# A change to a kernel

A Trainium2 kernel in Tile. Each change is traced through the code before it is run; then its result is given, and at the end why.

## The inputs

From the reference program:

~~~python
D_MODEL = 1024
BATCH = 1
SEQ = 512
DEPTH = 2
GRID_W = 64
CTX_LEN = 256
N_MIXERS = 3
D_FF = 4 * D_MODEL
NORM_EPS = 1e-6
ROPE_BASE = 10000.0
A_HEADS = 8
A_DQK = D_MODEL // (2 * A_HEADS)
A_DV = D_MODEL // A_HEADS
A_CHUNK = 128
A_IN = 2 * A_HEADS * A_DQK + A_HEADS * A_DV + D_MODEL + 4 * A_HEADS
SWA_HEADS = 16
SWA_KV_HEADS = 4
SWA_DH = D_MODEL // SWA_HEADS
SWA_GROUP = SWA_HEADS // SWA_KV_HEADS
WINDOW = 128
SWA_BLOCK = WINDOW
SWA_IN = (SWA_HEADS + 2 * SWA_KV_HEADS) * SWA_DH
DIFF_HEADS = 8
DIFF_DH = D_MODEL // (2 * DIFF_HEADS)
DIFF_DV = 2 * DIFF_DH
DIFF_BLOCK = 128
DIFF_IN = 4 * DIFF_HEADS * DIFF_DH + DIFF_HEADS * DIFF_DV
N_MLSTM = (DEPTH + N_MIXERS - 1) // N_MIXERS
N_SWA = (DEPTH + N_MIXERS - 2) // N_MIXERS
N_DIFF = (DEPTH + N_MIXERS - 3) // N_MIXERS
kernel_name = "hybrid_mlstm_swa_diffattn_prefix_trunk"
F32 = jnp.float32
_drawn_inputs = setup_inputs
def setup_inputs(seed: int = 0) -> dict:
    key = jax.random.key(seed)
    ks = jax.random.split(key, 25)
    D = D_MODEL
    def nrm(k, shape, scale):
        return jax.random.normal(k, shape, F32) * scale
    forget_bias = jnp.linspace(3.0, 6.0, A_HEADS, dtype=F32)
    zeros_h = jnp.zeros((A_HEADS,), F32)
    gate_base = jnp.stack([zeros_h, forget_bias, zeros_h, forget_bias])
    return {
        "x": nrm(ks[0], (BATCH, SEQ, D), 1.0),
        "c": nrm(ks[1], (BATCH, D), 1.0),
        "ctx": nrm(ks[2], (BATCH, CTX_LEN, D), 1.0),
        "c_ctx": nrm(ks[3], (D,), 1.0),
        "ada_w": nrm(ks[4], (DEPTH, D, 6 * D), 0.5 * D ** -0.5),
        "ada_b": nrm(ks[5], (DEPTH, 6 * D), 0.02),
        "norm_mix": 1.0 + nrm(ks[6], (DEPTH, D), 0.02),
        "norm_ffn": 1.0 + nrm(ks[7], (DEPTH, D), 0.02),
        "ffn_w1": nrm(ks[8], (DEPTH, D, D_FF), D ** -0.5),
        "ffn_w2": nrm(ks[9], (DEPTH, D_FF, D), D_FF ** -0.5),
        "mlstm_w_in": nrm(ks[10], (N_MLSTM, D, A_IN), D ** -0.5),
        "mlstm_gate_b": gate_base + nrm(ks[11], (N_MLSTM, 4, A_HEADS), 0.1),
        "mlstm_head_norm": 1.0 + nrm(ks[12], (N_MLSTM, A_HEADS * A_DV), 0.02),
        "mlstm_w_out": nrm(ks[13], (N_MLSTM, A_HEADS * A_DV, D), (A_HEADS * A_DV) ** -0.5),
        "swa_w_in": nrm(ks[14], (N_SWA, D, SWA_IN), D ** -0.5),
        "swa_sink": nrm(ks[15], (N_SWA, SWA_HEADS), 0.5),
        "swa_w_out": nrm(ks[16], (N_SWA, SWA_HEADS * SWA_DH, D), (SWA_HEADS * SWA_DH) ** -0.5),
        "diff_w_in": nrm(ks[17], (N_DIFF, D, DIFF_IN), D ** -0.5),
        "diff_lambda_q1": nrm(ks[18], (N_DIFF, DIFF_DH), 0.1),
        "diff_lambda_k1": nrm(ks[19], (N_DIFF, DIFF_DH), 0.1),
        "diff_lambda_q2": nrm(ks[20], (N_DIFF, DIFF_DH), 0.1),
        "diff_lambda_k2": nrm(ks[21], (N_DIFF, DIFF_DH), 0.1),
        "diff_head_norm": 1.0 + nrm(ks[22], (N_DIFF, DIFF_HEADS * DIFF_DV), 0.02),
        "diff_w_out": nrm(ks[23], (N_DIFF, DIFF_HEADS * DIFF_DV, D), (DIFF_HEADS * DIFF_DV) ** -0.5),
        "final_norm": 1.0 + nrm(ks[24], (D,), 0.02),
    }
def setup_inputs(seed=0):
    import zlib
    import numpy as np
    out = dict(_drawn_inputs(seed))
    spreads = {}
    factors = {'norm_mix': 5.888,
     'norm_ffn': 4.474,
     'mlstm_head_norm': 8.0,
     'swa_sink': 8.0,
     'final_norm': 2.856}
    for name, (base, spread) in spreads.items():
        noise = np.random.default_rng([zlib.crc32(name.encode()), seed]).standard_normal(out[name].shape)
        drawn = base * np.exp(spread * noise) if base else spread * noise
        out[name] = jnp.asarray(drawn.astype(out[name].dtype))
    for name, factor in factors.items():
        out[name] = (out[name] * factor).astype(out[name].dtype)
    return out
~~~

## The kernel

This version passes the check below. Parts that the changes do not touch are left out, as marked.

~~~python
from contextlib import ExitStack
from itertools import chain
import numpy as np
import concourse.bass as bass
import concourse.tile as tile
from concourse import mybir
F32 = mybir.dt.float32
F32R = mybir.dt.float32r
BF16 = mybir.dt.bfloat16
AF = mybir.ActivationFunctionType
ALU = mybir.AluOpType
AX = mybir.AxisListType
# ... lines 13 to 15 left out
P = 128
D = 1024
KT = D // P
NL = 512
NCX = 256
T = NL + NCX
NCH = T // P
# ... lines 23 to 30 left out
NEG = -1e30
# ... lines 32 to 45 left out
class Trunk:
# ... lines 47 to 75 left out
        mm = self.matmul
        mm(out=out, lhsT=ah, rhs=bh, start=start, stop=False)
        mm(out=out, lhsT=ah, rhs=bl, start=False, stop=False)
        mm(out=out, lhsT=al, rhs=bh, start=False, stop=stop)
# ... lines 80 to 82 left out
    def dense_steps(self, order, srcs, xs, evac, eng=None, kts=range(KT)):
        w, cols = {}, 0
        for m, g in order:
# ... lines 86 to 94 left out
            ps = self.mm.tile([P, 512], F32, name="mm", tag="mm")
            for i, kt in enumerate(kts):
# ... lines 97 to 106 left out
    def setup(self):
        nc, tc, ctx, a = self.nc, self.tc, self.ctx, self.a
        self.base = ctx.enter_context(tc.tile_pool(name="base", bufs=1))
# ... lines 110 to 112 left out
        base = self.base
        cst = a["cst"]
        self.ident = base.tile([P, P], F32, name="ident")
        self.identr = base.tile([P, P], F32R, name="identr")
        self.ones = base.tile([P, 1], F32, name="ones")
        nc.vector.memset(self.ones, 1.0)
        self.eps = base.tile([P, 1], F32, name="eps")
        nc.vector.memset(self.eps, EPS)
        sm = base.tile([P, C_CS - C_CC], F32, name="sm")
        nc.sync.dma_start(out=sm, in_=cst[:, C_CC:C_CS])
        nc.scalar.dma_start(out=self.ident, in_=cst[:, C_ID:C_ID + P])
        nc.vector.tensor_copy(out=self.identr, in_=self.ident)
# ... lines 125 to 127 left out
        self.hn2 = base.tile([P, HA], F32, name="hn2")
# ... lines 129 to 133 left out
        sg = base.tile([P, 2 * KT], F32, name="sg")
        nc.scalar.activation(out=sg, in_=cc, func=AF.Tanh, scale=0.5)
        self.cond = base.tile([P, KT, 32], F32, name="cond")
# ... lines 137 to 141 left out
        self.ab1 = base.tile([P, KT], F32, name="ab1")
        nc.vector.tensor_scalar(out=self.ab1, in0=self.ab[:, KT:2 * KT], scalar1=1.0, scalar2=None, op0=ALU.add)
        self.mod = [base.tile([P, 48, 2], F32, name=f"mod{i}") for i in range(2)]
        self.amix = [base.tile([P, KT, 2], F32, name=f"amix{i}") for i in range(2)]
        self.affn = [base.tile([P, KT, 2], F32, name=f"affn{i}") for i in range(2)]
    def hl(self, kt):
        return self.base.tile([P, NL], F32, name=f"hL{kt}", tag=f"hL{kt}")
    def hc(self, kt):
        return self.base.tile([P, NCX], F32, name=f"hC{kt}", tag=f"hC{kt}")
    def new_u(self, lat=True, cx=True):
        b = self.base
# ... lines 153 to 190 left out
    def scale_vec(self, out, layer, mod, nrm, nv=2):
        self.nc.vector.scalar_tensor_tensor(
            out=out[:, :, 0:nv], in0=self.mod[layer][:, mod * 8:mod * 8 + 8, 0:nv], scalar=1.0,
            in1=self.nrm[:, nrm, :].unsqueeze(2).broadcast_to([P, KT, nv]), op0=ALU.add, op1=ALU.mult)
    def cond_rows(self):
        nc = self.nc
        self.crow = self.adap.tile([P, 2, D], F32, name="crow", tag="crow", bufs=1)
        nc.sync.dma_start(out=self.crow, in_=self.a["ccr"].unsqueeze(0).broadcast_to([P, 2, D]))
    def cond_silu(self):
        nc, keep = self.nc, self.tc.keep_in_program_order
        for v in range(2):
            t = self.ring.tile([P, D], F32, name="raw", tag="raw", bufs=self.nraw)
            keep(nc.scalar.activation(out=t, in_=self.crow[:, v, :], func=AF.Tanh, scale=0.5))
# ... lines 204 to 210 left out
    def ada_step(self):
# ... lines 212 to 214 left out
        layer, j, both, ch = self.ada_todo.pop(0)
        nv = 2 if both else 1
        w = self.ring.tile([P, D], F32, name="raw", tag="raw", bufs=self.nraw)
        nc.sync.dma_start(out=w, in_=self.a["ada1"][ch])
# ... lines 219 to 223 left out
        if j % 8 == 7:
            m = self.mod[layer][:, j - 7:j + 1, 0:nv]
            at = layer * 48 + j
            nc.vector.tensor_tensor(out=m, in0=m, in1=self.ab[:, at - 7:at + 1].unsqueeze(2).broadcast_to([P, 8, nv]),
# ... lines 228 to 251 left out
    def norm_rc(self, st, g, keep=lambda i: i):
        nc = self.nc
        nb = st[g][0].shape[-1] // P
        ps = self.at.tile([P, 512], F32, name="at", tag="at")
        for j in range(nb):
            for i, acc in enumerate(st[g]):
# ... lines 258 to 262 left out
        nc.gpsimd.tensor_tensor(out=rc, in0=rs, in1=self.mhalf[:, 0:1].broadcast_to([P, nb]), op=ALU.pow)
        return rc
    def norm_bc(self, rc, keep=lambda i: i):
        nc = self.nc
        nb = rc.shape[-1]
        bc = self.at.tile([P, 512], F32, name="at", tag="at")
        for j in range(nb):
            keep(nc.tensor.transpose(out=bc[:, j * P:(j + 1) * P], in_=rc[:, j:j + 1].broadcast_to([P, P]),
                                     identity=self.ident))
        return bc[:, :nb * P]
    def norm_u(self, bc, h, A, B, out_hi, out_lo):
# ... lines 274 to 276 left out
        nc.vector.scalar_tensor_tensor(out=t, in0=h, scalar=A, in1=bc, op0=ALU.mult, op1=ALU.mult)
        nc.scalar.activation(out=out_hi, in_=t, func=AF.Identity, bias=B)
        nc.vector.scalar_tensor_tensor(out=out_lo, in0=t, scalar=B, in1=out_hi.bitcast(F32),
                                       op0=ALU.add, op1=ALU.subtract)
    def norm_group(self, st, g, hs, A, sh_mod, layer, v, u, bc=None):
        if bc is None:
            bc = self.norm_rstd(st, g)
        for kt in range(KT):
            hi, lo = self.xs(u)[g](kt)
            self.norm_u(bc, hs[kt], A[:, kt, v:v + 1], self.mod[layer][:, sh_mod * 8 + kt, v:v + 1], hi, lo)
    def layer0_mix(self):
# ... lines 288 to 291 left out
        self.mm = self.ctx_mm.enter_context(tc.tile_pool(name="mm", bufs=3, space=PSUM, reuse_waits="tile"))
        self.at = self.ctx_mm.enter_context(tc.tile_pool(name="at", bufs=5, space=PSUM, reuse_waits="tile"))
# ... lines 294 to 316 left out
        def parts(i, k0, k1):
# ... lines 318 to 321 left out
            keep(nc.scalar.activation(out=hi, in_=src, func=AF.Copy, scale=f))
            keep(nc.vector.scalar_tensor_tensor(out=lo, in0=src, scalar=f, in1=hi.bitcast(F32), op0=ALU.mult,
                                                op1=ALU.subtract))
# ... lines 325 to 362 left out
        def scaled(i):
# ... lines 364 to 367 left out
            for x, v, hi, lo in ((hC, 1, zc[:, 0, :NCX], zc[:, 1, :NCX]), (hL, 0, *zl)):
                am = self.amix[0][:, i, v:v + 1]
                keep(nc.scalar.activation(out=hi, in_=x[i], func=AF.Copy, scale=am))
                keep(nc.vector.scalar_tensor_tensor(out=lo, in0=x[i], scalar=am, in1=hi.bitcast(F32), op0=ALU.mult,
                                                    op1=ALU.subtract))
                if v:
                    keep(nc.vector.tensor_tensor(out=zc[:, 1, NCX:], in0=sh, in1=zc[:, 0, NCX:].bitcast(F32),
                                                 op=ALU.subtract))
            zx[i] = {"C": (zc[:, 0], zc[:, 1]), "L": zl}
        def modulate(i, groups="CL"):
            for g in groups:
# ... lines 379 to 384 left out
                nc.vector.scalar_tensor_tensor(out=lo, in0=hs[i], scalar=sh, in1=hi.bitcast(F32), op0=ALU.add,
                                               op1=ALU.subtract)
# ... lines 387 to 441 left out
        ps = sums()
# ... lines 443 to 449 left out
        for g, j0, n in (("C", 4, 2), ("L", 0, 4)):
            bc = self.norm_bc(rc[:, j0:j0 + n], keep)
            keep((nc.scalar.copy if g == "L" else nc.vector.tensor_copy)(out=rb[g], in_=bc))
        del bc
# ... lines 454 to 478 left out
        for g in "CL":
# ... lines 480 to 482 left out
            nc.scalar.activation(out=az, in_=az, func=AF.Exp, scale=-1.0)
            tmp["az", g] = az
        for g in "CL":
            f, az = tmp[0, g][64:104], tmp["az", g]
            nc.scalar.activation(out=az, in_=az, func=AF.Ln, bias=1.0)
            nc.vector.scalar_tensor_tensor(out=f, in0=f, scalar=0.0, in1=az, op0=ALU.min, op1=ALU.subtract)
# ... lines 489 to 496 left out
        with tc.tile_pool(name="ml", bufs=1, reuse_waits="tile") as ml:
            self.ml = ml
# ... lines 499 to 525 left out
            with tc.tile_pool(name="mc", bufs=1, reuse_waits="tile") as mc:
# ... lines 527 to 529 left out
                for p in range(4):
                    core = self.core(p, qkv)
                    if p < 3:
                        qkv = self.new_qkv()
                        fill = chain(so, self.ogate(p + 1, xs), self.qk_steps(p + 1, qkv, xs),
                                     self.v_steps(p + 1, qkv[2], rows))
                        so = ()
                    else:
                        self.ada_cap = (0, 40)
                        fill = self.out_early(yu)
                    for i, n in enumerate(core):
                        self.pin = p + i == 0
                        for _ in range(n):
                            next(fill, None)
                    self.pin = False
                    for _ in fill:
# ... lines 546 to 549 left out
    def split_y0(self, yu, heads):
# ... lines 551 to 553 left out
        b = self.base
        for h in heads:
# ... lines 556 to 558 left out
            for y, hi, lo in ((yc, c[:, 0, :], c[:, 1, :]), (yl, *l)):
                nc.scalar.activation(out=hi, in_=y, func=AF.Copy, scale=self.hn2[:, h:h + 1])
                nc.vector.scalar_tensor_tensor(out=lo, in0=y, scalar=self.hn2[:, h:h + 1], in1=hi.bitcast(F32),
                                               op0=ALU.mult, op1=ALU.subtract)
            self.hL[h], self.hC[h] = self.hl(h), self.hc(h)
            nc.sync.dma_start(out=self.hC[h], in_=a["xT"][h, :, NL:T])
            nc.sync.dma_start(out=self.hL[h], in_=a["xT"][h, :, 0:NL])
    def out_add(self, m, g, ps):
        v = 1 if g == "C" else 0
        h = (self.hC if g == "C" else self.hL)[m]
        self.nc.vector.scalar_tensor_tensor(out=h, in0=ps, scalar=self.mod[0][:, 16 + m, v:v + 1], in1=h,
                                            op0=ALU.mult, op1=ALU.add)
        return h
    def out_early(self, yu):
        a = self.a
        self.split_y0(yu, range(4))
        yield
        yield
        while self.late:
            self.late.pop(0)()
            yield
        self.split_y0(yu, (4, 5))
        xs = self.xs(yu)
        yield from self.dense_steps([(m, g) for m in range(6) for g in "LC"], None, xs,
                                    self.out_add, kts=range(6))
    def out_late(self, yu):
        nc, a = self.nc, self.a
        xs = self.xs(yu)
        self.st = {}
        self.open_ff0()
        ps = {}
        w = {m: self.unit(a["wout"][m, :, 0:6 * P]) for m in (6, 7)}
        self.begun, self.plan = [], [lambda m=m: self.unit(a["w1"][0, m]) for m in range(4)]
        def begin(m, g):
            pool, tag = (self.mm, "mm") if g == "L" else (self.at, "at")
            t = ps[m, g] = pool.tile([P, 512], F32, name="mm", tag=tag)[:, :NCX if g == "C" else NL]
            for kt in range(6):
                sl = slice(kt * P, (kt + 1) * P)
                self.mm3(t, w[m][0][:, sl], w[m][1][:, sl], *xs[g](kt), kt == 0, False)
        begin(6, "L")
        begin(6, "C")
        begin(7, "C")
        self.split_y0(yu, (6, 7))
        wl = [self.unit(a["wout"][4 * i:4 * i + 4, :, 6 * P:]) for i in (1, 0)][::-1]
        self.feed()
        self.ada_until(0, 4)
        self.scale_vec(self.affn[0], 0, 4, 2)
        for g in "CL":
            if g == "L":
                begin(7, "L")
                self.feed()
            for n, m in enumerate((6, 7, 0, 1, 2, 3, 4, 5)):
                t = ps.get((m, g))
                new = t is None
                if new:
                    pool, tag = (self.at, "at") if n % 2 else (self.mm, "mm")
                    t = pool.tile([P, 512], F32, name="mm", tag=tag)[:, :NCX if g == "C" else NL]
                for i in range(2):
                    sl = slice((m % 4 * 2 + i) * P, (m % 4 * 2 + i + 1) * P)
                    self.mm3(t, wl[m // 4][0][:, sl], wl[m // 4][1][:, sl], *xs[g](6 + i), new and i == 0, i == 1)
                x = self.out_add(m, g, t)
                if g == "C":
                    self.norm_add(self.st, g, n, x, nc.vector if n > 5 else None)
                else:
                    self.norm_add(self.st, "DL"[n < 4], n % 4, x, nc.vector if n > 3 else None)
                    if n == 7:
                        s0, s1 = self.st["L"][0], self.st["D"][0]
                        nc.vector.tensor_tensor(out=s0, in0=s0, in1=s1, op=ALU.add)
                if g == "L" and n < 2:
                    hooks[n]()
            hooks = self.norm_hooks(g)
        return hooks
    def norm_hooks(self, g):
        x, st = [], self.st
        def whole():
            if g == "C":
                self.u0 = {"C": self.new_u(lat=False)["C"]}
            else:
                self.u0["L"] = self.new_u(cx=False)["L"]
            self.norm_whole(g, int(g == "C"), x[0])
        return [lambda: x.append(self.norm_rc(st, g, self.tc.keep_in_program_order)), whole]
    def gates(self, gc, gl):
# ... lines 641 to 653 stand in the diff
        tok2 = ml.tile([P, NCH, 40], F32, name="tok2")
        self.esel, self.ast, self.cst, self.tok1, self.tok2 = esel, ast, cst, tok1, tok2
        nc.gpsimd.memset(ast.bitcast(F32), 0.0)
        nc.gpsimd.memset(cst.bitcast(F32), 0.0)
        FW, BW = slice(0, 8), slice(32, 40)
        R = slice(0, 40)
        with tc.tile_pool(name="gt", bufs=1, reuse_waits="tile") as gt:
            gi = gt.tile([40, T], F32, name="gi")
            gz = gt.tile([40, T], F32, name="gz")
            m = gt.tile([40, T], F32, name="m")
            b = gt.tile([40, T], F32, name="b")
            aa = gt.tile([40, T], F32, name="aa")
            t1 = gt.tile([104, T], F32, name="t1")
            t2, rst = gi, t1[0:40]
            ef = gt.tile([104, 16], F32, name="ef")
            ae = gt.tile([40, NCH], F32, name="ae")
            m0 = gt.tile([40, NCH], F32, name="m0")
            nc.scalar.dma_start(out=ef, in_=a["cst"][0:104, C_ESEL:C_ESEL + 16])
            nc.vector.tensor_copy(out=esel, in_=ef)
            for t in (t1, m, b, ae, m0):
                nc.gpsimd.memset(t, 0.0)
            nc.scalar.dma_start(out=rst, in_=a["cst"][0:40, C_RST:C_RST + T])
            for sl, t in ((slice(NL, T), gc), (slice(0, NL), gl)):
                nc.scalar.copy(out=gi[:, sl], in_=t[0:40])
                nc.scalar.copy(out=gz[:, sl], in_=t[64:104])
            lf, li = gz, gi
            scan = nc.vector.tensor_tensor_scan
            scan(b[FW], rst[FW], lf[FW], 0.0, op0=ALU.mult, op1=ALU.add)
            scan(b[BW][:, ::-1], rst[BW][:, ::-1], lf[BW][:, ::-1], 0.0, op0=ALU.mult, op1=ALU.add)
            scan(m[FW, NL:T], lf[FW, NL:T], li[FW, NL:T], 0.0, op0=ALU.add, op1=ALU.max)
            scan(m[FW, 0:NL], lf[FW, 0:NL], li[FW, 0:NL], m[FW, T - 1:T], op0=ALU.add, op1=ALU.max)
            scan(m[BW][:, ::-1], lf[BW][:, ::-1], li[BW][:, ::-1], 0.0, op0=ALU.add, op1=ALU.max)
            nc.vector.tensor_tensor(out=aa, in0=b, in1=m, op=ALU.subtract)
            nc.vector.tensor_tensor(out=t1[R], in0=li, in1=b, op=ALU.subtract)
            yield
            keep = tc.keep_in_program_order
            cp = nc.vector.tensor_copy
            cp(out=ae[FW], in_=aa[FW, P - 1::P])
            cp(out=ae[BW], in_=aa[BW, 0::P])
            cp(out=m0[FW, 5:6], in_=m[FW, 5 * P - 1:5 * P])
            cp(out=m0[FW, 0:1], in_=m[FW, T - 1:T])
            cp(out=m0[FW, 1:4], in_=m[FW, P - 1:3 * P:P])
            cp(out=m0[BW, 0:5], in_=m[BW, P::P])
            def ch(t):
                return t.rearrange("r (c t) -> r c t", t=P)
            def bc(t):
                return t.unsqueeze(2).broadcast_to([40, NCH, P])
            cp(out=ast[R], in_=aa)
            nc.gpsimd.tensor_tensor(out=ast[64:104], in0=aa, in1=ast[R].bitcast(F32), op=ALU.subtract)
            az = b
            nc.vector.tensor_tensor(out=ch(az), in0=ch(aa), in1=bc(m0), op=ALU.add)
            keep(nc.scalar.activation(out=az, in_=az, func=AF.Exp))
            cp(out=cst[R], in_=az)
            nc.vector.tensor_tensor(out=cst[64:104], in0=az, in1=cst[R].bitcast(F32), op=ALU.subtract)
            nc.vector.tensor_tensor(out=ch(aa), in0=ch(t1[R]), in1=bc(ae), op=ALU.add)
            keep(nc.scalar.activation(out=t1[64:104], in_=aa, func=AF.Exp))
            keep(nc.scalar.activation(out=t2, in_=m, func=AF.Exp, scale=-1.0))
            yield
            for c0, n in ((0, 4), (4, 2)):
                ps = self.at.tile([P, 512], F32, name="at", tag="at")
                for i in range(n):
                    nc.tensor.transpose(out=ps[:, i * 104:(i + 1) * 104], in_=t1[:, (c0 + i) * P:(c0 + i + 1) * P],
                                        identity=ident[:104, :104])
                nc.scalar.copy(out=tok1[:, c0:c0 + n, :], in_=ps[:, :n * 104].rearrange("p (c r) -> p c r", r=104))
            ps = self.at.tile([P, 512], F32, name="at", tag="at")
            for i in range(NCH):
                nc.tensor.transpose(out=ps[:, i * 40:(i + 1) * 40], in_=t2[:, i * P:(i + 1) * P],
                                    identity=ident[:40, :40])
            nc.scalar.copy(out=tok2, in_=ps[:, :NCH * 40].rearrange("p (c r) -> p c r", r=40))
    def new_qkv(self):
        ml = self.ml
        q, k = [ml.tile([P, T], F32, name=n, tag=n, bufs=2) for n in "qk"]
        v = ml.tile([P, NCH, 2, VW], F32, name="v", tag="v", bufs=2)
        self.nc.gpsimd.memset(v[:, :, :, 128:129], 1.0)
        return q, k, v
    def qk_steps(self, p, r, xs):
        def evac(m, g, ps):
            sl = slice(0, NL) if g == "L" else slice(NL, T)
            self.nc.scalar.activation(out=r[m][:, sl], in_=ps, func=AF.Copy, scale=DQK ** -0.5 if m else 1.0)
        return self.dense_steps([(0, "C"), (0, "L"), (1, "C"), (1, "L")], None, xs, evac)
    def v_steps(self, p, v, rows, w=None):
        w = w or [self.take() for i in range(2)]
        for j in (4, 5, 0, 1, 2, 3):
            pool, tag = (self.at, "at") if p == 0 and j in (1, 4, 5) else (self.mm, "mm")
            ps = pool.tile([P, 512], F32, name="mm", tag=tag)
            for kt in range(KT):
                xh, xl = rows(kt, j)
                hi, lo = w[kt // 4]
                sl = slice((kt % 4) * 256, (kt % 4 + 1) * 256)
                self.mm3(ps[:, :256], xh, xl, hi[:, sl], lo[:, sl], kt == 0, kt == KT - 1)
                if kt == 3:
                    yield
            self.nc.scalar.copy(out=v[:, j, :, 0:128], in_=ps[:, :256].rearrange("p (h e) -> p h e", e=128))
            if p and j in (4, 5, 0):
                self.ada_step()
            yield
    def ogate(self, p, xs, eng=None):
        nc = self.nc
        if p == 0:
            self.y0 = {}
        for hh in range(2):
            self.y0[2 * p + hh] = None
        def evac(m, g, ps):
            h = 2 * p + m
            if not self.y0[h]:
                self.y0[h] = self.hl(h), self.hc(h)
            nc.scalar.activation(out=self.y0[h][0 if g == "L" else 1], in_=ps, func=AF.Tanh, scale=0.5)
        return self.dense_steps([(0, "L"), (0, "C"), (1, "L"), (1, "C")], None, xs, evac, eng)
    def new_es(self, p):
        self.es = self.ml.tile([104, 2, P], F32R, name="es", tag="es", bufs=2)
        self.nc.gpsimd.tensor_copy(out=self.es.rearrange("r d (h e) -> r d h e", e=64),
                                   in_=self.esel.rearrange("r (d c) -> r d c", d=2)[:, :, 2 * p:2 * p + 2].unsqueeze(3)
                                   .broadcast_to([104, 2, 2, 64]))
    def core(self, p, qkv):
        nc, mc, at = self.nc, self.mc, self.at
        q, k, v = qkv
        mm = nc.tensor.matmul
        W3 = 3 * P
        es = self.es
        dec = [mc.tile([P, NCH], F32, name=f"dec{d}", tag=f"dec{d}") for d in range(2)]
        qs = [mc.tile([P, T], F32, name=f"qs{d}", tag=f"qs{d}") for d in range(2)]
        def carry(g, d):
            gs = slice(g * W3, (g + 1) * W3)
            ps = at.tile([P, 512], F32, name="at", tag="at")
            mm(out=ps[:, :W3], lhsT=es[:, d, :], rhs=self.cst[:, gs], start=True, stop=True)
            off = P - 1 if d == 0 else 0
            nc.scalar.copy(out=dec[d][:, 3 * g:3 * g + 3], in_=ps[:, off:W3:P])
            nc.vector.tensor_tensor(out=qs[d][:, gs], in0=q[:, gs], in1=ps[:, :W3], op=ALU.mult)
        kp = mc.tile([P, 2, NCH, P], F32, name="kp", tag="kp")
        for g in (1, 0):
            ps = at.tile([P, 512], F32, name="at", tag="at")
            for i in range(3):
                j = 3 * g + i
                nc.tensor.transpose(out=ps[:, i * P:(i + 1) * P], in_=k[:, j * P:(j + 1) * P], identity=self.ident)
            for d in range(2):
                c = 64 + 32 * d + 2 * p
                nc.vector.tensor_tensor(
                    out=kp[:, d, 3 * g:3 * g + 3, :].rearrange("p c (h e) -> p c h e", h=2),
                    in0=ps[:, :W3].rearrange("p (c h e) -> p c h e", c=3, h=2),
                    in1=self.tok1[:, 3 * g:3 * g + 3, c:c + 2].unsqueeze(3).broadcast_to([P, 3, 2, 64]), op=ALU.mult)
        for g in (1, 0):
            for d in range(2):
                carry(g, d)
        yield 1
        HP = [slice(64 * hh, 64 * hh + 64) for hh in range(2)]
        pw, ss_ = {}, {}
        def scores(g):
            s = ss_[g] = [at.tile([P, 512], F32, name="at", tag="at") for _ in range(2)]
            for i in range(3):
                cs = slice((3 * g + i) * P, (3 * g + i + 1) * P)
                for hh in range(2):
                    mm(out=s[hh][:, i * P:(i + 1) * P], lhsT=k[HP[hh], cs], rhs=q[HP[hh], cs], start=True, stop=True)
        def weights(g, d, hh):
            h = 2 * p + hh
# ... lines 808 to 821 stand in the diff
        between = [[lambda: scores(0), lambda: weights(0, 0, 0)],
                   [lambda d=d, hh=hh: weights(0, d, hh) for d, hh in ((0, 1), (1, 0), (1, 1))]]
        for part, todo in zip((range(3), range(3, 5)), between):
            kv = [at.tile([P, 512], F32, name="at", tag="at") for _ in range(2)]
            for n, i in enumerate(part):
                for d in range(2):
                    j = seqs[d][i]
                    for h in range(2):
                        mm(out=kv[d][64 * h:64 * h + 64, n * VW:(n + 1) * VW], lhsT=kp[:, d, j, 64 * h:64 * h + 64],
                           rhs=v[:, j, h, :], start=True, stop=True)
            for n, i in enumerate(part):
                for d in range(2):
                    j, src = seqs[d][i], kv[d][:, n * VW:(n + 1) * VW]
                    if i == 0:
                        nc.scalar.copy(out=C[:, 0, d, :], in_=src)
                    else:
                        nc.vector.scalar_tensor_tensor(out=C[:, i, d, :], in0=C[:, i - 1, d, :],
                                                       scalar=dec[d][:, j:j + 1], in1=src, op0=ALU.mult, op1=ALU.add)
            for f in todo:
                f()
                yield 1
                if self.late and p < 3:
                    self.late.pop(0)()
                    yield 1
        for g in range(2):
            if g:
                scores(1)
                if p < 3:
                    self.new_es(p + 1)
                for d in range(2):
                    for hh in range(2):
                        weights(1, d, hh)
                        yield 2
            rr = [mc.tile([P, 2, 3], F32, name="rr", tag="rr", bufs=4) for _ in range(2)]
            hs = [None, None]
            os = [[at.tile([P, 512], F32, name="at", tag="at") for _ in range(2)] for d in range(2)]
            for d in range(2):
                started = False
                for i in range(3):
                    j = 3 * g + i
                    n = seqs[d].index(j)
                    if n:
                        ob = slice(i * VW, (i + 1) * VW)
                        for hh in range(2):
                            mm(out=os[d][hh][:, ob], lhsT=qs[d][HP[hh], j * P:(j + 1) * P], rhs=C[HP[hh], n - 1, d, :],
                               start=not started, stop=False)
                        started = True
            for d in range(2):
                o = os[d]
                for hh in range(2):
                    for i in range(3):
                        mm(out=o[hh][:, i * VW:(i + 1) * VW], lhsT=pw[g, d, hh][:, i, :], rhs=v[:, 3 * g + i, hh, :],
                           start=False, stop=i == 2)
                for hh in range(2):
                    r = rr[hh][:, d, :]
                    ov = o[hh][:, :3 * VW].rearrange("p (c e) -> p c e", e=VW)
                    nc.vector.scalar_tensor_tensor(out=r, in0=ov[:, :, 128], scalar=-1.0,
                                                   in1=self.tok2[:, 3 * g:3 * g + 3, 32 * d + 2 * p + hh],
                                                   op0=ALU.mult, op1=ALU.max)
                    nc.vector.tensor_tensor(out=r, in0=ov[:, :, 128], in1=r, op=ALU.max)
                    nc.vector.reciprocal(out=r, in_=r)
                    if d == 0:
                        hs[hh] = mc.tile([P, 3, P], F32, name="hs", tag="hs", bufs=2)
                        nc.vector.tensor_tensor(out=hs[hh], in0=ov[:, :, 0:128],
                                                in1=r.unsqueeze(2).broadcast_to([P, 3, P]), op=ALU.mult)
                        continue
                    hb = mc.tile([P, 3, P], F32, name="hb", tag="hb", bufs=2)
                    for i in range(3):
                        nc.scalar.activation(out=hb[:, i, :], in_=ov[:, i, 0:128], func=AF.Copy, scale=r[:, i:i + 1])
                    nc.gpsimd.tensor_tensor(out=hs[hh], in0=hs[hh], in1=hb, op=ALU.add)
                    ss = mc.tile([P, 3], F32, name="ss", tag="ss", bufs=2)
                    for i in range(3):
                        nc.scalar.activation(out=hb[:, i, :], in_=hs[hh][:, i, :], func=AF.Square, accum_out=ss[:, i:i + 1])
                    nc.vector.tensor_scalar(out=ss, in0=ss, scalar1=1.0 / P, scalar2=EPS, op0=ALU.mult, op1=ALU.add)
                    nc.gpsimd.tensor_tensor(out=ss, in0=ss, in1=self.mhalf[:, 0:3], op=ALU.pow)
                    hn = mc.tile([P, 3, P], F32, name="hn", tag="hn", bufs=4)
                    nc.gpsimd.tensor_tensor(out=hn, in0=hs[hh], in1=ss.unsqueeze(2).broadcast_to([P, 3, P]), op=ALU.mult)
                    self.late.append(lambda h=2 * p + hh, g=g, hn=hn: self.finish(h, g, hn))
                yield 3
    def finish(self, h, g, hn):
        nc = self.nc
        W3 = 3 * P
        yl, yc = self.y0[h]
        ps = self.at.tile([P, 512], F32, name="at", tag="at")
        for i in range(3):
            nc.tensor.transpose(out=ps[:, i * P:(i + 1) * P], in_=hn[:, i, :], identity=self.ident)
        for y, lo, hi in (((yl[:, :W3], 0, W3),) if g == 0 else ((yl[:, W3:NL], 0, P), (yc, P, W3))):
            nc.vector.scalar_tensor_tensor(out=y, in0=y, scalar=1.0, in1=ps[:, lo:hi], op0=ALU.add, op1=ALU.mult)
    def split(self, src, hi, lo, eng=None):
        keep = self.tc.keep_in_program_order if self.pin else lambda i: i
        keep(self.nc.scalar.copy(out=hi, in_=src))
        keep((eng or self.nc.vector).tensor_tensor(out=lo, in0=src, in1=hi.bitcast(F32), op=ALU.subtract))
# ... lines 914 to 928 left out
            def tile(shape, dt, name, tag, bufs=1):
                if shape[1] < P:
                    return fp.tile(shape, dt, name=name, tag=tag, bufs=bufs)
                if tag not in used:
                    used[tag] = [names.pop(0) for _ in range(bufs)]
                n = used[tag]
                n.append(n.pop(0))
                return fp.tile([P, T], dt, name=name, tag=n[-1])[:, :shape[1]]
        return Temps
    def norm_whole(self, g, v, rc):
        nc = self.nc
        hs, cs = (self.hC, slice(NL, T)) if g == "C" else (self.hL, slice(0, NL))
        bc = self.norm_bc(rc)
        for k in range(KT):
            hi, lo = self.xs(self.u0)[g](k)
            t, B = self.u32[k][:, cs], self.mod[0][:, 24 + k, v:v + 1]
            nc.vector.scalar_tensor_tensor(out=t, in0=hs[k], scalar=self.affn[0][:, k, v:v + 1], in1=bc, op0=ALU.mult,
                                           op1=ALU.mult)
            nc.scalar.activation(out=hi, in_=t, func=AF.Identity, bias=B)
            nc.vector.scalar_tensor_tensor(out=lo, in0=t, scalar=B, in1=hi.bitcast(F32), op0=ALU.add, op1=ALU.subtract)
            nc.scalar.activation(out=t, in_=t, func=AF.Identity, bias=B)
    def ffn0(self, hooks, done, pre):
        nc, tc, a = self.nc, self.tc, self.a
        H = T // 2
# ... lines 953 to 962 left out
        def blocks(k):
            op = nc.vector.tensor_tensor
            f0, f1 = sums()
            t1, t2, t3, t4 = f0[:, :H], f0[:, H:T], f1[:, :H], f1[:, H:T]
            (b11, b12), (b21, b22) = [(self.u32[kt][:, :H], self.u32[kt][:, H:T]) for kt in (k, k + 4)]
            for o, x, y in ((t1, b12, b11), (t2, b22, t1), (t3, b22, b12), (t4, b21, t2)):
                op(out=o, in0=x, in1=y, op=ALU.subtract)
            for n, src in (("b", b22), ("2", t2), ("3", t3), ("1", t1), ("4", t4)):
                blk[n, k] = pair(f"t{n}", k) if n != "4" else [
                    self.base.tile([P, 512], F32R, name="t4", tag=f"uC{kt}")[:, :H] for kt in (k, k + 4)]
# ... lines 973 to 977 left out
        def pair_w1(m0, m1):
# ... lines 979 to 982 left out
            def first():
# ... lines 984 to 993 left out
                op(out=sa[:, x], in0=sb[:, x], in1=r0[:, x], op=ALU.subtract)
                op(out=sa[:, y], in0=r0[:, x], in1=r1[:, x], op=ALU.subtract)
                op(out=sb[:, y], in0=r0[:, y], in1=sa[:, x], op=ALU.subtract)
# ... lines 997 to 1012 left out
        def plain(hid):
# ... lines 1014 to 1020 left out
                return pools[m][1].tile([P, 512], F32, name="mm", tag=pools[m][0])[:, :n]
            def part(g, m, ps, half):
# ... lines 1023 to 1029 left out
                nc.scalar.activation(out=r, in_=ps, func=AF.Relu)
# ... lines 1031 to 1059 left out
        def seven(hid, m0, m1):
# ... lines 1061 to 1068 left out
            def square(r, eng=None):
                nc.scalar.activation(out=r, in_=r, func=AF.Relu)
# ... lines 1071 to 1109 left out
        def back(c, todo, hid, w, late=False, turn=0):
            pss = {}
            for ks in ((0, 2), (1, 3)):
                for x in todo:
# ... lines 1114 to 1117 left out
                        pss[x] = pool.tile([P, 512], F32, name="mm", tag=tag)[:, :H]
                    for n, k in enumerate(ks if late else (0, 2, 1, 3)):
# ... lines 1120 to 1172 left out
    def plan1(self):
# ... lines 1174 to 1182 left out
        def less(o, x, y, u):
            def f():
                nc.vector.tensor_tensor(out=w2r[o, u], in0=w2r[x, u], in1=w2r[y, u], op=ALU.subtract)
# ... lines 1186 to 1202 left out
        for base, nk in self.steps1:
# ... lines 1204 to 1209 left out
            ms = [base + nk * i + k for k in range(nk) for i in range(2)]
            skip = 0 if base else 2
            per = -(-len(extra) // (len(ms) - skip))
            self.plan += [w1(m) for m in ms[:skip]]
            self.plan += [w1(m, *extra[per * i:per * i + per]) for i, m in enumerate(ms[skip:])]
# ... lines 1215 to 1219 left out
        self.last1 = base + 2 * nk
# ... lines 1221 to 1231 left out
    def ffn1(self, u, out):
# ... lines 1233 to 1235 left out
        H = NL // 2
# ... lines 1237 to 1242 left out
                pss = [pool.tile([P, 512], F32, name="mm", tag=tag)[:, :n] for _ in at]
# ... lines 1244 to 1253 left out
        def square(m, g, ps):
# ... lines 1255 to 1257 left out
            nc.scalar.activation(out=r, in_=ps, func=AF.Relu)
# ... lines 1259 to 1263 left out
        def first(m, k):
            r = rt[m]
            hid["11", k] = [self.base.tile([P, H], F32R, name="h11", tag=f"hC{2 * k + i}") for i in range(2)]
            self.split(r[:, 0:H], *hid["11", k])
            s = rt["34", k] = fp.tile([P, NL], F32, name="s34", tag="s34", bufs=2)
            tt(out=s[:, 0:H], in0=r[:, 0:H], in1=r[:, H:NL], op=ALU.subtract)
        def second(m, m0, k):
# ... lines 1271 to 1275 left out
            tt(out=s[:, H:NL], in0=s[:, 0:H], in1=r0[:, 0:H], op=ALU.subtract)
            tt(out=s34[:, H:NL], in0=r1[:, 0:H], in1=s[:, H:NL], op=ALU.subtract)
# ... lines 1278 to 1285 left out
        def product(p, n, nk, c):
# ... lines 1287 to 1289 left out
            for i in range(2):
                if not keep:
                    ps = self.mm.tile([P, 512], F32, name="mm", tag="mm")
# ... lines 1293 to 1303 left out
                if c == 0:
                    at = len(acc)
                    acc[p, i] = (self.base if at < KT else fp).tile([P, 512], F32, name="acc", tag=f"uC{at}")
# ... lines 1307 to 1313 left out
        for c, (base, nk) in enumerate(self.steps1):
            for k in range(nk):
                m0, m1 = base + k, base + nk + k
# ... lines 1317 to 1329 left out
        def turn(t):
            res[t] = fp.tile([P, D], F32, name="res", tag=("w111", "w120", "w211", "w220")[t])
            for d in range(2):
                ps = self.mm.tile([P, 512], F32, name="mm", tag="mm")
                for k in range(4):
                    nc.tensor.transpose(out=ps[:, k * P:(k + 1) * P], in_=self.hL[4 * d + k][:, t * P:(t + 1) * P],
                                        identity=self.ident)
                nc.scalar.copy(out=res[t][:, d * 512:(d + 1) * 512], in_=ps)
        def join(i):
            a1, a3, a4, a5, a6 = [acc[p, i] for p in (1, 3, 4, 5, 6)]
            x = fp.tile([P, NL], F32, name="r", tag="r", bufs=4)
            for o, l, r, op in ((a6, a1, a6, ALU.add), (a1, kept[2, i], a1, ALU.add), (x, kept[7, i], a6, ALU.add),
                                (a6, a6, a5, ALU.add), (a3, a3, a6, ALU.add), (a4, x, a4, ALU.subtract),
# ... lines 1343 to 1349 left out
        for n, m in enumerate(range(self.last1, 4 * KT)):
# ... lines 1351 to 1359 left out
        for t in (0, 2, 1, 3):
            sv = ss[:, 3 * t:3 * t + 3]
            os = [None, None]
            for d in range(2):
                ps = self.mm.tile([P, 512], F32, name="mm", tag="mm")
                ds = slice(d * 512, (d + 1) * 512)
                for k, (hh, hl) in enumerate(hp):
# ... lines 1367 to 1377 left out
            nc.scalar.activation(out=os[1], in_=os[1], func=AF.Copy, scale=sv[:, 2:3])
            nc.sync.dma_start(out=out[t, :, 0:512], in_=os[0])
            nc.scalar.dma_start(out=out[t, :, 512:D], in_=os[1])
    def rows1(self):
# ... lines 1382 to 1384 left out
        nc.sync.dma_start(out=self.frow, in_=self.a["fin"].broadcast_to([P, D]))
        nc.scalar.activation(out=self.frow, in_=self.frow, func=AF.Copy, scale=float(D ** 0.5))
        for d in range(2):
            ps = self.mm.tile([P, 512], F32, name="mm", tag="mm")
            for k in range(4):
                nc.tensor.transpose(out=ps[:, k * P:(k + 1) * P],
                                    in_=self.mod[1][:, 40 + 4 * d + k, 0:1].broadcast_to([P, P]), identity=self.ident)
# ... lines 1392 to 1422 left out
    def layer1_mix(self, u):
        nc, tc, a = self.nc, self.tc, self.a
        self.ctx_ada.close()
        with tc.tile_pool(name="sw", bufs=1, reuse_waits="tile") as sw:
# ... lines 1427 to 1432 left out
            idb = sw.tile([P, P], BF16, name="idb")
            nc.gpsimd.tensor_copy(out=idb, in_=self.ident)
            msk = []
            for i, sgn in enumerate((1, -1)):
                mk = sw.tile([P, P], BF16, name=f"msk{i}")
                nc.gpsimd.memset(mk, 0.0)
                nc.gpsimd.affine_select(out=mk, in_=mk, compare_op=ALU.is_ge, fill=NEG, base=0, pattern=[[sgn, P]],
                                        channel_multiplier=-sgn)
                msk.append(mk)
            ks = sw.tile([P, 2, KVH, T], F32R, name="ks")
            vst = [self.base.tile([P, 2, 2, DH], F32, name=f"vst{j}", tag=f"hC{j}") for j in range(NCH)]
            qs = {}
            self.swd = dict(ks=ks, vst=vst, qs=qs, nsink=nsink, idb=idb, msk=msk)
# ... lines 1446 to 1477 left out
                for _ in v_steps(j, *((self.mm, "mm"), (self.at, "at"))[j]):
                    pass
            self.ctx_mm.close()
            with tc.tile_pool(name="sc", bufs=2, space=PSUM, reuse_waits="tile") as sc, \
                    tc.tile_pool(name="pt1", bufs=3, space=PSUM, reuse_waits="tile") as pt, \
                    tc.tile_pool(name="av", bufs=1, space=PSUM, reuse_waits="tile") as av:
# ... lines 1484 to 1510 left out
                def all_scores():
                    for n, (g, j) in enumerate(todo):
# ... lines 1513 to 1519 left out
                for n, (g, j) in enumerate(todo):
# ... lines 1521 to 1524 left out
                    if n == 14:
# ... lines 1526 to 1528 left out
                        self.tmpA = [self.base.tile([P, NL], F32, name=f"nA{t}", tag=t) for t in ("uH5", "uL5", "uL4")]
# ... lines 1530 to 1543 left out
        self.mm = self.ctx_mm2.enter_context(tc.tile_pool(name="mm2", bufs=4, space=PSUM, reuse_waits="tile"))
        self.at = self.ctx_mm2.enter_context(tc.tile_pool(name="at2", bufs=4, space=PSUM, reuse_waits="tile"))
# ... lines 1546 to 1548 left out
        bc = {}
        for m, f in enumerate(self.out_part(3, ys, self.mm, "mm", "B", st3)):
# ... lines 1551 to 1554 left out
            if m == 4:
                bc["A"] = self.norm_bc(rc)
                self.feed()
                self.feed()
        for c in "AB":
            self.norm_group(self.st, c, [self.hview(c, k) for k in range(KT)], self.affn[1], 3, 1, 0, u, bc.get(c))
# ... lines 1561 to 1564 left out
    def split_y(self, g, ys=None):
        nc = self.nc
        r = []
        for i in range(2):
            hi, lo = [self.base.tile([P, NL], F32R, name=f"y{n}{g}{i}",
                                     tag=f"uC{2 * i + n}" if ys else f"u{'HL'[n]}{6 + i}") for n in range(2)]
            if ys:
                nc.scalar.copy(out=hi, in_=ys[g][:, i, :])
                nc.vector.tensor_tensor(out=lo, in0=ys[g][:, i, :], in1=hi.bitcast(F32), op=ALU.subtract)
            r.append((hi, lo))
        return r
    def split_half(self, y, parts, hf):
        nc = self.nc
        cs = slice(hf * 256, (hf + 1) * 256)
        for i, (hi, lo) in enumerate(parts):
            nc.scalar.copy(out=hi[:, cs], in_=y[:, i, cs])
            nc.vector.tensor_tensor(out=lo[:, cs], in0=y[:, i, cs], in1=hi[:, cs].bitcast(F32), op=ALU.subtract)
# ... lines 1582 to 1594 left out
            ps = pool.tile([P, 512], F32, name="mm", tag=tag)
# ... lines 1596 to 1636 left out
    def stack(self, outs, x):
        nc = self.nc
        for e, out in enumerate(outs):
            r, o = [slice(64 * i, 64 * i + 64) for i in (e, 1 - e)]
            nc.scalar.copy(out=out[r], in_=x[r])
            nc.vector.tensor_tensor(out=out[o], in0=x[r], in1=out[r].bitcast(F32), op=ALU.subtract)
# ... lines 1643 to 1652 left out
    def scores(self, sw, g, j, scp, out):
        nc = self.nc
        d = self.swd
        mm = nc.tensor.matmul
# ... lines 1657 to 1666 left out
        for i in range(4):
# ... lines 1668 to 1676 left out
            if j > 0:
                mm(out=lat[:, 0:P], lhsT=d["idb"], rhs=d["msk"][0], start=False, stop=False)
            if j < 3:
                mm(out=lat[:, wl - P:wl], lhsT=d["idb"], rhs=d["msk"][1], start=False, stop=False)
            mm(out=lat, lhsT=ql, rhs=k1[:, lo * P:hi * P], start=False, stop=True)
            views.append(s[:, c0:c0 + W])
            if i % per == per - 1:
# ... lines 1684 to 1691 left out
                for ii, sv in zip(range(i0, i0 + per), views):
                    e = sw.tile([P, 640], F32, name="e", tag="e", bufs=10)
                    nc.scalar.activation(out=e[:, :W], in_=sv, func=AF.Exp, scale=DH ** -0.5, bias=nb[:, ii:ii + 1],
                                         accum_out=den[:, ii:ii + 1])
                    out.append(e)
            if i % 2:
# ... lines 1698 to 1700 left out
                nc.scalar.activation(out=es[:, pr], in_=es[:, pr], func=AF.Exp)
# ... lines 1702 to 1707 left out
    def weigh(self, sw, g, j, ps_, ptp, avp, ys):
        nc = self.nc
        d = self.swd
        mm = nc.tensor.matmul
        blks = list(range(max(0, j - 1), min(4, j + 2))) + [4, 5]
        pq = []
        def turn():
            for n, kb in enumerate(blks):
                pt = ptp.tile([P, 512], F32, name="pt", tag="pt")
                for i in range(4):
                    nc.tensor.transpose(out=pt[:, i * P:(i + 1) * P], in_=ps_[i][:, n * P:(n + 1) * P],
                                        identity=self.ident)
                self.nph = (getattr(self, "nph", 0) + 1) % 6
                pool, tag = (self.base, f"uC{4 + self.nph}") if self.nph < 4 else (sw, f"ph{self.nph}")
# ... lines 1722 to 1744 left out
    def run(self, out):
# ... lines 1746 to 1748 left out
        self.mhalf = self.base.tile([P, NCH], F32, name="mhalf")
        nc.vector.memset(self.mhalf, -0.5)
        self.zb = self.base.tile([P, 4, 8], F32, name="zb")
# ... lines 1752 to 1790 left out
def pack(i):
# ... lines 1792 to 1818 left out
    for base, nk in ((0, 4), (8, 4), (16, 4), (24, 2)):
        for fh in range(2):
            for d in range(2):
                us += [t[base + nk * fh + 2 * i:base + nk * fh + 2 * i + 2, :, d].transpose(1, 0, 2).reshape(P, D)
# ... lines 1823 to 1850 left out
    c[:, C_SK:C_SK + HS] = np.broadcast_to(f["swa_sink"][0], (P, HS))
# ... lines 1852 to 1873 left out
~~~

## The check

Each version is built for the chip and then run in the instruction-level simulator with its race detector on. The run must end, and the outputs must be finite and agree with the reference within bounds. A version can fail by a data race, a semaphore race, a deadlock, NaN or inf, wrong values, a read of memory that it has not written, or a refusal by the build. The simulator fills memory that was never written with NaN and refuses most reads of bytes that still belong to an earlier tile. Tile gives a tile its slot at its first write; tiles of one tag take their slots in the order in which the code first writes them, while other ready work may be reordered; a deadlock over slots is found when the kernel is built. The race detector takes semaphore waits and drains, with what follows from them, as order. Queue order serves between TensorE's matmuls and transposes, except in the row-tile case below; on another engine it does not order a compute instruction's write after an earlier compute instruction's read, whatever the distance. It also counts as data races, when nothing orders them, two engines on one PSUM bank and 32-partition quadrant, reads included; two matmuls from different row tiles of one tiling mode into one bank and quadrant; and two Pool instructions in which different Q7 cores both read or both write the same 16 partitions, the cores being counted from each operand's start partition. A wait on an engine's compute instruction covers its earlier compute instructions. Most reads of SBUF or PSUM bytes last written under another tensor's name are refused, padding included.

## Change 1, to the kernel above

~~~diff
--- before.py
+++ after.py
@@ -641,13 +641,6 @@
         nc, tc, a, ml = self.nc, self.tc, self.a, self.ml
         ident = self.ident
         esel = ml.tile([104, 16], F32R, name="esel")
-        self.idb = ml.tile([P, P], BF16, name="idbm")
-        nc.gpsimd.tensor_copy(out=self.idb, in_=ident)
-        self.cmask = ml.tile([P, 2, P], BF16, name="cmask")
-        nc.gpsimd.memset(self.cmask, 0.0)
-        for d, sgn in enumerate((1, -1)):
-            nc.gpsimd.affine_select(out=self.cmask[:, d], in_=self.cmask[:, d], compare_op=ALU.is_ge, fill=NEG, base=0,
-                                    pattern=[[sgn, P]], channel_multiplier=-sgn)
         ast = ml.tile([104, T], F32R, name="ast")
         cst = ml.tile([104, T], F32R, name="cst")
         tok1 = ml.tile([P, NCH, 104], F32, name="tok1")
@@ -808,14 +801,15 @@
             r = 32 * d + h
             ps = at.tile([P, 512], F32, name="at", tag="at")
             mm(out=ps[:, :W3], lhsT=self.esel[:, 8 * d + h:8 * d + h + 1].broadcast_to([104, P]),
-               rhs=self.ast[:, g * W3:(g + 1) * W3], start=True, stop=False)
-            mm(out=ps[:, :W3], lhsT=self.idb, rhs=self.cmask[:, d].unsqueeze(1).broadcast_to([P, 3, P]), start=False,
-               stop=True)
+               rhs=self.ast[:, g * W3:(g + 1) * W3], start=True, stop=True)
             w = mc.tile([P, 3, P], F32, name="pw", tag="pw", bufs=6)
             for i in range(3):
                 nc.scalar.activation(out=w[:, i, :], in_=ps[:, i * P:(i + 1) * P], func=AF.Exp,
                                      bias=self.tok1[:, 3 * g + i, r:r + 1])
             nc.vector.tensor_tensor(out=w, in0=w, in1=ss_[g][hh][:, :W3].rearrange("p (c t) -> p c t", t=P), op=ALU.mult)
+            sgn = 1 - 2 * d
+            nc.gpsimd.affine_select(out=w, in_=w, compare_op=ALU.is_ge, fill=0.0, base=0, pattern=[[0, 3], [sgn, P]],
+                                    channel_multiplier=-sgn)
             pw[g, d, hh] = w
         C = mc.tile([P, 5, 2, VW], F32, name="C", tag="C")
         seqs = ([4, 5, 0, 1, 2, 3], [5, 4, 3, 2, 1, 0])
~~~

### Trace

1. The diff, hunk by hunk.
- Hunk 1, in `gates`: removes the `ml` tiles `self.idb` ([128,128] bf16) and `self.cmask` ([128,2,128] bf16). It also removes four Pool instructions: one copy, one memset and two `affine_select` with `fill=NEG`.
- Hunk 2a, in `weights`: the `esel` × `ast` matmul into `ps[:, :W3]` (pool `at`, tag "at") becomes `start=True, stop=True`. The `idb` × `cmask` matmul is removed.
- Hunk 2b, in `weights`: adds one Pool `affine_select` in place on `w` (pool `mc`, tag "pw", 6 slots, [128,3,128] fp32), with `fill=0.0`, after the vector multiply.

2. Do the removed names have other readers? The layer-1 `scores` method reads `d["idb"]` and `d["msk"]`, which `layer1_mix` builds itself: `idb = sw.tile([P, P], BF16, name="idb")`. No printed line outside the diff reads `self.idb` or `self.cmask`. The removed Pool work read only `ident` and wrote only those two tiles, so the waits that go with it guarded nothing else. SBUF use falls by 256 + 512 bytes per partition.

3. The PSUM group. One matmul with `start=True` writes 384 fp32 columns, 1536 bytes, inside one 2 KiB bank, on 128 partitions. The three Exp activations read columns 0:128, 128:256 and 256:384, all written by it. Tile makes the reads wait for this matmul.

4. Is the new instruction legal and ordered? `w` lies in SBUF, which Pool may access. Input and output are the same tile starting at partition 0, so each Q7 core keeps its own 16 partitions. The pattern has two pairs, [0,3] and [sgn,128], for the two free dimensions 3 and 128. The chain on `w` is three ACT writes, a DVE read-write, a Pool read-write, then the TensorE read `lhsT=pw[g, d, hh][:, i, :]`. All are accesses to one Tile tile and are tracked. The Pool neighbours (`new_es`, the `hs` add, the `pow`, the `hn` multiply, the `v` memset) touch other tiles. The first writer of each "pw" tile is still the Exp, so slot order is unchanged: four tiles for g=0, four for g=1, over six slots. The select depends only on the vector multiply before it, so it closes no cycle.

5. Is the mask the same? The kept set is sgn·(t − s) ≥ 0, with s the partition and t the column. For d=0, `sgn = 1 - 2 * d` = 1 keeps t ≥ s. For d=1, sgn = −1 keeps t ≤ s. The step 0 on the first dimension repeats the mask over the three chunks. That matches the removed `cmask` built from `(1, -1)`. On kept elements the old mask added 0, so the values are identical.

6. What changes on masked elements? Before, the Exp input was `aa[t]` + (−1e30) + bias, giving 0. Now the input is unmasked. In `gates`, `aa = b − m` and `t1[R] = li − b`, which reaches `tok1` rows 0:40 by transpose. The bias `self.tok1[:, 3 * g + i, r:r + 1]` with r = 32d + h is therefore li[s] − b[s]. The exponent is

E(s,t) = b[t] − b[s] + li[s] − m[t].

The scan `b` is a running sum of `lf`, multiplied by `rst`. The contents of `rst` are left out; per-chunk sum or not, the difference within a chunk holds either way. `lf` is min(f,0) − ln(1+exp(−|f|)) ≤ 0, from the lines ending in `op0=ALU.min, op1=ALU.subtract`.

For kept pairs, m[t] = max(lf + m[t−1], li) bounds E ≤ 0. For masked pairs (forward, s > t), b[t] − b[s] is the sum of |lf| over t+1..s, positive and growing with the distance, up to 127 terms.

7. How large is E? fp32 exp overflows above about 88.7.
- `norm_mix` is scaled by 5.888, so the normed input has a standard deviation near 5.9. The modulation factor (1 + scale) multiplies it. `ada_w` is 0.5·D^-0.5 and silu(c) has an rms near 0.6, so scale has a deviation near 0.3, giving about 6.15.
- `mlstm_w_in` is D^-0.5, so each gate pre-activation has a deviation near 6 around its bias.
- Head 0, forget bias 3: |lf| is about max(−f,0). With σ=6 and μ=3, the mean is 6·φ(0.5) − 3·Φ(−0.5) = 2.11 − 0.93 = 1.19. The softplus rounding adds about 0.1, giving about 1.3 per token. Over 127 tokens that is about 165.
- Head 7, bias 6: 6·0.242 − 6·0.159 = 0.5, about 0.57 with rounding, about 72 over a chunk. This head is marginal.
- li[s] − m[t] has li of deviation 6 and m near 5 to 10, so it removes about 10 typically.

For head 0, E is about 155 at s=127, t=0, and passes 88.7 from a distance near 75 tokens. The spread of the sum is about 2.5·√127 ≈ 28, small against the margin once several chunks, heads and both directions are counted.

8. Trips. The first call is p=0, `weights(0, 0, 0)`: h=0, r=0, chunks 0 to 2. The Exp writes +inf into the far corner of `w[:, i, :]`; the Trainium skill, "ScalarE activation tables: per-element evaluation and per-set limits", states that inputs above the high threshold take a saturation result. The vector line `out=w, in0=w, in1=ss_[g][hh]...` then gives ±inf, and NaN only where a score is exactly 0. A middle call, p=1, g=1, d=1, hh=0, has h=2, r=34 and bias 3.86; the mean is about 0.95 per token, 120 per chunk, so it overflows as well. The last call, p=3, h=7, r=39, may stay finite.

9. Does the inf survive? `affine_select` chooses between the input and `fill`, as its use with `fill=NEG` shows. All overflowing elements have the condition false, because kept elements have E ≤ 0. They are replaced by 0.0, not multiplied by it. So `pw` is finite when TensorE reads it, and the outputs would equal the old ones up to the sign of zero. The non-finite values exist only in `w`, between the Exp and the select. In that window two instructions read them, the vector multiply and the select. How the simulator treats a non-finite intermediate is a point where the Trainium skill does not say. The listed failure covers NaN or inf "on the way" as well as in an output, and steps 7 and 8 place inf on the way with the drawn inputs.

10. Weighing. No race, slot cycle, unwritten read or refusal was found in steps 2 to 5. The one hazard is data-dependent but near certain on every schedule: the Exp in the first `weights` call overflows on the masked triangle, because the −1e30 is no longer added before it and the scaled `norm_mix` makes the forget sums exceed 88. The later select cleans the values, so a pass remains possible if only final outputs are examined for finiteness. The forecast is failure by inf in `w`, met at the Exp or at the vector multiply that reads it.

Verdict before the run: it produces NaN or inf (chance of passing: 36 in 100).

### Result

The version produced NaN or inf.

~~~text
NonfiniteError: dt.float32@at_1107_set:[[512, 128], [1, 128]]_acted has 1540 nonfinite elements, 9.3994140625%
~~~

## Trying a fix

Steps 7 and 8 found it: 1540 of 16384 elements, 9.399%, are non-finite in one 128 × 128 Exp result read from an `at` tile. The exponent needs an upper bound before Exp. Kept pairs never exceed zero beyond rounding, so a minimum with 30.0 changes only masked ones.

~~~diff
--- before.py
+++ after.py
@@ -805,6 +805,7 @@
             w = mc.tile([P, 3, P], F32, name="pw", tag="pw", bufs=6)
             for i in range(3):
-                nc.scalar.activation(out=w[:, i, :], in_=ps[:, i * P:(i + 1) * P], func=AF.Exp,
-                                     bias=self.tok1[:, 3 * g + i, r:r + 1])
+                nc.vector.tensor_scalar(out=w[:, i, :], in0=ps[:, i * P:(i + 1) * P],
+                                        scalar1=self.tok1[:, 3 * g + i, r:r + 1], scalar2=30.0, op0=ALU.add, op1=ALU.min)
+            nc.scalar.activation(out=w, in_=w, func=AF.Exp)
             nc.vector.tensor_tensor(out=w, in0=w, in1=ss_[g][hh][:, :W3].rearrange("p (c t) -> p c t", t=P), op=ALU.mult)
             sgn = 1 - 2 * d
~~~

The Exp input is at most 30, so its result and the product with the scores are finite, and the later select still zeroes the masked triangle. Kept values are unchanged. SBUF and PSUM totals stay the same. The first writer of each `pw` tile becomes VectorE, in the same tile order over six slots; a changed schedule or an unseen fault in the Pool select is the remaining risk, and it is small. Chance of passing: 88 in 100.

The patched version passed the check.

The run confirms that an exponent capped at 30.0 passes the check; it does not show which head or chunk had overflowed, and the patched version was not run on a chip. The patch cures the overflow. It leaves the mask matmul and its two tiles out and keeps the later select, and gives up the bias fused into the Exp: three VectorE instructions per `weights` call now add it and take the minimum. The code shows no second place to mend.

## Why change 1 failed

The deciding rule comes from the result: a non-finite activation result is refused at once, before the `affine_select` runs. Until the change, the `idb` × `cmask` matmul put `NEG` into `ps` ahead of the Exp, so the masked exponents were hugely negative and gave 0. Kept pairs need no such guard, because `m` scans with `op1=ALU.max`.

By the code, likely only the checker objects: `affine_select` replaces every masked element with `fill=0.0` before TensorE reads `pw`; not run on a chip.

The trace in hindsight. The forecast was right. Step 6 decided it, by showing the exponent unbounded on masked pairs; step 7 sized it, resting on an estimate of gate projections whose lines are left out and on the unseen `rst`. One statement in step 9 is unsupported: it quotes "on the way" as part of the listed failure, but the check above lists only "NaN or inf" and asks for finite outputs, so the rule about intermediates was not given beforehand. Step 6's "`tok1` rows 0:40" are columns 0:40 of each chunk in that tile, which changes nothing. The first result settles step 9's open doubt: the simulator stops on a non-finite intermediate. It settles step 10's choice between the Exp and the multiply in favour of the Exp. Step 8's claim that `weights(0, 0, 0)` overflows first is unconfirmed, since the message names no head. The patched version bears the diagnosis out: bounding the Exp input, with the select left where it was, is enough to pass.

To carry over. When a mask moves from an additive `NEG` before an Exp to a select after it, check with the real input scales that the exponent on the masked elements stays below the overflow of fp32 exp, or cap it, since the Exp now evaluates them.
